# A change to a kernel

A Trainium2 kernel in raw Bass. Each change is traced through the code before it is run; then its result is given, and at the end why.

## The inputs

From the reference program:

~~~python
D_MODEL = 1024
BATCH = 1
SEQ = 512
DEPTH = 1
DEC_BATCH = 1
DEC_SEQ = 512
PAST_LEN = 128
MEM_LEN = 256
MLA_HEADS = 8
QK_NOPE_DIM = 64
QK_ROPE_DIM = 32
V_HEAD_DIM = 64
Q_LORA_RANK = 384
KV_LORA_RANK = 256
MLA_WIDTH = MLA_HEADS * V_HEAD_DIM
FNET_GROUPS = 4
FNET_GROUP_DIM = 128
FNET_WIDTH = FNET_GROUPS * FNET_GROUP_DIM
MIX_WIDTH = MLA_WIDTH + FNET_WIDTH
IN_WIDTH = Q_LORA_RANK + KV_LORA_RANK + QK_ROPE_DIM + FNET_WIDTH
XATTN_HEADS = 4
XATTN_HEAD_DIM = D_MODEL // XATTN_HEADS
D_FF = -(-8 * D_MODEL // (3 * 256)) * 256
ROPE_BASE = 10000.0
Q_BLOCK = 128
NORM_EPS = 1e-6
kernel_name = "hymba_mla_fnet_memory_encoder"
_drawn_inputs = setup_inputs
def setup_inputs(seed: int = 0) -> dict:
    key = jax.random.key(seed)
    ks = jax.random.split(key, 24)
    f32 = jnp.float32
    def w(k, shape, fan_in):
        return jax.random.normal(k, shape, f32) * (fan_in ** -0.5)
    def gain(k, shape):
        return 1.0 + 0.01 * jax.random.normal(k, shape, f32)
    L = DEPTH
    return {
        "x_prompt": jax.random.normal(ks[0], (BATCH, SEQ, D_MODEL), f32),
        "x_sample": jax.random.normal(ks[1], (DEC_BATCH, DEC_SEQ, D_MODEL), f32),
        "mem_prompt": jax.random.normal(ks[2], (BATCH, MEM_LEN, D_MODEL), f32),
        "mem_sample": jax.random.normal(ks[3], (DEC_BATCH, MEM_LEN, D_MODEL), f32),
        "ln_mix_g": gain(ks[4], (L, D_MODEL)),
        "w_in": w(ks[5], (L, D_MODEL, IN_WIDTH), D_MODEL),
        "q_norm_g": gain(ks[6], (L, Q_LORA_RANK)),
        "w_uq": w(ks[7], (L, Q_LORA_RANK, MLA_HEADS * (QK_NOPE_DIM + QK_ROPE_DIM)), Q_LORA_RANK),
        "kv_norm_g": gain(ks[8], (L, KV_LORA_RANK)),
        "w_ukv": w(ks[9], (L, KV_LORA_RANK, MLA_HEADS * (QK_NOPE_DIM + V_HEAD_DIM)), KV_LORA_RANK),
        "w_fnet": w(ks[10], (L, FNET_GROUPS, FNET_GROUP_DIM, FNET_GROUP_DIM), FNET_GROUP_DIM),
        "w_out": w(ks[11], (L, MIX_WIDTH, D_MODEL), MIX_WIDTH),
        "ln_x_g": gain(ks[12], (L, D_MODEL)),
        "mem_norm_g": gain(ks[13], (L, D_MODEL)),
        "w_xq": w(ks[14], (L, D_MODEL, D_MODEL), D_MODEL),
        "w_xkv": w(ks[15], (L, D_MODEL, 2 * D_MODEL), D_MODEL),
        "w_xo": w(ks[16], (L, D_MODEL, D_MODEL), D_MODEL),
        "ln_ffn_g": gain(ks[17], (L, D_MODEL)),
        "w_gate_up": w(ks[18], (L, D_MODEL, 2 * D_FF), D_MODEL),
        "w_down": w(ks[19], (L, D_FF, D_MODEL), D_FF),
        "final_norm_g": gain(ks[20], (D_MODEL,)),
    }
def setup_inputs(seed=0):
    import zlib
    import numpy as np
    out = dict(_drawn_inputs(seed))
    spreads = {}
    factors = {'ln_mix_g': 8.0,
     'q_norm_g': 8.0,
     'kv_norm_g': 8.0,
     'ln_x_g': 8.0,
     'mem_norm_g': 8.0,
     'ln_ffn_g': 8.0,
     'final_norm_g': 5.908}
    for name, (base, spread) in spreads.items():
        noise = np.random.default_rng([zlib.crc32(name.encode()), seed]).standard_normal(out[name].shape)
        drawn = base * np.exp(spread * noise) if base else spread * noise
        out[name] = __import__('jax').numpy.asarray(drawn.astype(out[name].dtype))
    for name, factor in factors.items():
        out[name] = (out[name] * factor).astype(out[name].dtype)
    return out
~~~

## The kernel

This version passes the check below. Parts that the changes do not touch are left out, as marked.

~~~python
from contextlib import ExitStack
import numpy as np
import concourse.bass as bass
from concourse import mybir
F32 = mybir.dt.float32
F32R = mybir.dt.float32r
ALU = mybir.AluOpType
ACT = mybir.ActivationFunctionType
AX = mybir.AxisListType
ds = bass.ds
P = 128
BANK = 512
BANKS = 8
# ... lines 14 to 16 left out
    def __init__(self, sem, per, bias=0):
        self.sem, self.per, self.bias = sem, per, bias
    def at(self, g, n):
        return self.bias + g * self.per + n
# ... lines 21 to 37 left out
def build(nc, x, mem, tables, ln_pair, w_in, q_norm_g, w_uq, kv_norm_g, w_ukv, w_fnet, w_out, ln_x_g,
          mem_norm_g, w_xq, w_xkv, w_xo, w_gate_up, w_down, final_norm_g, y):
    G, S, D = x.shape
    M = mem.shape[1]
    QR, KR = w_uq.shape[0], w_ukv.shape[0]
    FG, FD = w_fnet.shape[0], w_fnet.shape[1]
    FW = FG * FD
    ROPE = w_in.shape[1] - QR - KR - FW
    HALF = ROPE // 2
    HEADS = 8
    DQ = w_uq.shape[1] // HEADS
# ... lines 49 to 54 left out
    T = S // P
    MT = M // P
    KD = D // P
    ZW = QR + KR + ROPE
    ZP = ZW // 2
    CQ, CK = QR // P, KR // P
    QP = HEADS * DQ // 2
    PAIRS = HEADS // 2
# ... lines 63 to 65 left out
    assert (T, FG, DV, ROOT, KD) == (4, 4, 64, T, 8) and DKV == P and FD == P and CHUNKS % 2 == 1
    OUT_ROWS = [(k + PAIRS) % KD for k in range(KD)]
    tiles, pass_end = [], {}
# ... lines 69 to 82 stand in the diff
    for name, count, product in order:
        TEN[name] = tenancies
        tenancies += count
        if product:
            weight, nk, col, n = product
# ... lines 88 to 99 left out
    with ctx:
        nc_base = (nc.sbuf_base + 63) // 64 * 64
        K = 1024
        def at(name, kb, shape, dt=F32):
            return nc.alloc_sbuf_tensor_at(name, shape, dt, offset=nc_base + int(kb * K))
        def sem(name):
            return ctx.enter_context(nc.semaphore(name))
# ... lines 107 to 113 left out
        dft_hi = at("dft_hi", 70, [P, 2, 4, P], F32R)
        dft_lo = at("dft_lo", 74, [P, 2, 4, P], F32R)
        cw_hi = at("cw_hi", 78, [P, FG, 2, P], F32R)
        cw_lo = at("cw_lo", 82, [P, FG, 2, P], F32R)
        act_hi = at("act_hi", 86, [P, KD, S], F32R)
        act_lo = at("act_lo", 102, [P, KD, S], F32R)
        R = 118
        dft_raw = at("dft_raw", R + 77, [P, 2, 4, P])
        chan_raw = at("chan_raw", R + 81, [P, 2, P])
        fnet_raw = at("fnet_raw", R + 82, [P, FG, P])
# ... lines 124 to 145 stand in the diff
        q_st = at("q_st", R + 30, [P, T, DQ])
        v_st = at("v_st", R + 32, [P, 2, T, 2 * DV], F32R)
        qt_hi = at("qt_hi", R + 36, [P, 2, S], F32R)
        qt_lo = at("qt_lo", R + 40, [P, 2, S], F32R)
        kt_hi = at("kt_hi", R + 80, [P, 2, S], F32R)
        kt_lo = at("kt_lo", R + 84, [P, 2, S], F32R)
        prob = at("prob", R + 44, [P, 2, T, S])
# ... lines 153 to 160 left out
        qx_hi = at("qx_hi", R + 32, [P, KD, S], F32R)
# ... lines 162 to 165 left out
        h2_tok = at("h2_tok", R + 44, [P, 2, D])
        m_tok = at("m_tok", R + 64, [P, MT, D])
# ... lines 168 to 183 left out
        ps = ctx.enter_context(nc.psum_tensor("ps", [P, BANKS, BANK], F32))
# ... lines 185 to 188 left out
        rowmax = stats[:, 32:40]
# ... lines 190 to 196 left out
        psum_full = Count(sem("psum_full"), tenancies, 8)
        psum_free = Count(sem("psum_free"), tenancies, 1)
# ... lines 199 to 217 left out
        hi_done = Count(sem("hi_done"), 0)
# ... lines 219 to 223 left out
        fodd_hi = Count(sem("fodd_hi"), FG)
        f_ready = Count(sem("f_ready"), FG)
        c_normed = Count(sem("c_normed"), 2 * T)
        krot = Count(sem("krot"), 6)
        qrot = Count(sem("qrot"), 6 * 2)
        staged = Count(sem("staged"), 2 * HEADS)
# ... lines 230 to 262 left out
        xo_free = Count(sem("xo_free"), 2 * XH)
# ... lines 264 to 272 stand in the diff
        scale = float(DQ) ** -0.5
        xscale = float(XD) ** -0.5
        def wait_tile_used(eng, g, w):
            if w in pass_end:
                eng.wait_ge(psum_full.sem, psum_full.at(g, pass_end[w]))
# ... lines 278 to 282 left out
        def ffn_used(eng, r, m):
# ... lines 284 to 298 left out
            else:
                eng.wait_ge(psum_full.sem, psum_full.at(G, first + (16 if j == 9 else 24) + r * 48))
        def swiglu_parts(i, chunk0, ten0):
# ... lines 302 to 316 stand in the diff
        @block.sync
        def _(sp):
# ... lines 319 to 351 left out
            def load_ffn(n, slot, src, shape3):
                sp.wait_ge(w_ready.sem, w_ready.at(G, n - RING + 1))
                dst = w_raw[:, slot, :]
                if shape3:
                    dst = dst.rearrange("p (s f) -> p s f", s=2)
# ... lines 357 to 382 left out
        def _(pool):
            pool.sem_inc(w_ready.sem, w_ready.bias)
            pool.sem_inc(y_ready.sem, y_ready.bias)
            def sub(out, whole, hi):
                return nc.gpsimd.tensor_tensor(out, whole, hi.bitcast(F32), ALU.subtract)
            def weight_lo(g, w):
                n = tiles[w % NW].shape[1]
# ... lines 390 to 398 stand in the diff
            sub(dft_lo[:], dft_raw[:], dft_hi[:]).then_inc(dft_ready, 1)
            for w in range(RING):
# ... lines 401 to 408 stand in the diff
                cos, sin = rope[:, 0], rope[:, 1]
                for i, (u, v) in enumerate(((a, cos), (b, sin), (b, cos), (a, sin))):
                    nc.gpsimd.tensor_tensor(k_rot[:, i], u, v, ALU.mult).then_inc(krot.sem, 1)
# ... lines 412 to 427 left out
            def head_out(g, h, pair, j, staging):
# ... lines 429 to 433 left out
                    pool.wait_ge(vs_ready.sem, vs_ready.at(g, min(h + 2, HEADS)))
# ... lines 435 to 452 stand in the diff
                    for j in range(2):
# ... lines 454 to 486 left out
        def _(act):
            def copy(out, in_):
                return nc.scalar.activation(out, in_, ACT.Copy)
# ... lines 490 to 496 left out
            def weights_hi(g, name, start=0, stop=None):
                nk = next(p[1] for m, _, p in order if m == name)
                for w in range(W[name] + start, W[name] + (nk if stop is None else stop)):
                    wait_tile_used(act, g, w)
                    weight_hi(g, w + RING)
            def square(g, n, src, junk, col, width):
                if n is not None:
                    act.wait_ge(squares.sem, squares.at(g, n))
                return nc.scalar.activation(junk, src, ACT.Square, scale=float(width) ** -0.5,
                                            accum_out=mean_sq[:, col:col + 1]).then_inc(squares.sem, 1)
            def root(g, n, start, cols):
                act.wait_ge(squares.sem, squares.at(g, n))
                nc.scalar.activation(std[:, start:start + cols], mean_sq[:, start:start + cols], ACT.Sqrt,
                                     bias=eps[:, 0:1]).then_inc(stds.sem, 1)
            def hi_out(g, ten, out, in_):
                act.wait_ge(psum_full.sem, psum_full.at(g, ten + 1))
                copy(out, in_).then_inc(hi_done.sem, 1)
            def bank(ten, n=BANK):
                return ps[:, ten % BANKS, 0:n]
            def tile4(ten):
                return bank(ten).rearrange("p (a b) -> p a b", b=P)
            def transposed_hi(g, name, t, dst, i=None):
                for j in range(2):
                    ten = TEN[name] + (2 * t if i is None else 0) + j
                    hi_out(g, ten, dst[:, 4 * j:4 * j + 4, (t if i is None else i) * P:((t if i is None else i) + 1) * P],
                           tile4(ten))
            def head_qk(g, h, slot):
                for j, dst in enumerate((qt_hi, kt_hi)):
                    act.wait_ge(qk_full.sem, qk_full.at(g, 2 * h + j + 1))
                    copy(dst[0:DQ, slot, :], ps[0:DQ, QK_BANK[j], :]).then_inc(qk_hi.sem, 1)
            def head_value(g, h, slot):
                act.wait_ge(t_full.sem, t_full.at(g, 5 * h - 5))
                copy(v_st[:, slot, :, 0:DV], kv_tok[:, :, ds(h * DKV + NOPE, DV)]).then_inc(vs_hi.sem, 1)
            def head_exp(g, h, slot, tiles=range(T)):
# ... lines 531 to 537 stand in the diff
                act.wait_ge(t_full.sem, t_full.at(g, 5 * h + b + 1))
                copy(pt_hi[:, b, :], ps[:, TV_BANK + (5 * slot + b) % 2, :]).then_inc(pt_hi_done.sem, 1)
            def head_low(g, h, slot):
                act.wait_ge(t_full.sem, t_full.at(g, 5 * h + 5))
                copy(y_low[0:DV, :], ps[DV:2 * DV, TV_BANK + (5 * slot + 4) % 2, :]).then_inc(y_low_done.sem, 1)
# ... lines 543 to 572 left out
            copy(dft_hi[:], dft_raw[:]).then_inc(const_mid, 1)
            for t in range(T):
                act.dma_start(x_res[:, T + t, :], x[1, t * P:(t + 1) * P, :]).then_inc(x1_in, 16)
            with act.Fori(0, G) as g:
                for f in range(KD):
# ... lines 578 to 613 stand in the diff
                with act.Fori(0, LOOPED) as i:
# ... lines 615 to 620 left out
                weights_hi(g, "out0", 0, 4)
                act.wait_ge(mem_in, (g + 1) * (MT + 1) * 16)
                for t in range(MT):
# ... lines 624 to 632 stand in the diff
                    square(g, None, x_res[:, g * T + t, :], junk2[:, t, :], t, D)
                root(g, 3 * T + MT, 0, T)
                for i, name in enumerate(("xk0", "xk1", "xv0", "xv1")):
                    weights_hi(g, name)
                    for f in range(4 if i < 2 else MT):
                        ten = TEN[name] + f
                        if i < 2:
# ... lines 640 to 651 stand in the diff
                        c = (h % 2) * T + t
# ... lines 653 to 656 left out
                def x_prob_t(h):
                    for b in range(MT):
                        act.wait_ge(xt_full.sem, xt_full.at(g, MT * h + b + 1))
                        copy(xpt_hi[:, h % 2, b, :], ps[:, XT_BANK[b], :]).then_inc(xt_hi.sem, 1)
                def x_out(h):
# ... lines 662 to 668 stand in the diff
# ... lines 669 to 734 left out
        def _(dve):
# ... lines 736 to 739 left out
            def sub(out, whole, hi):
                return nc.vector.tensor_tensor(out, whole, hi.bitcast(F32), ALU.subtract)
            def bank(ten, n=BANK):
                return ps[:, ten % BANKS, 0:n]
# ... lines 744 to 755 left out
            def transposed_lo(g, name, t, dst_hi, dst_lo):
                for j in range(2):
                    ten = TEN[name] + j
                    o = (slice(None), slice(4 * j, 4 * j + 4), slice(t * P, (t + 1) * P))
                    lo_out(g, HI[name] + j, ten, dst_lo[o], tile4(ten), dst_hi[o])
# ... lines 761 to 768 left out
            def head_qk(g, h, slot):
                for j, (hi, lo) in enumerate(((qt_hi, qt_lo), (kt_hi, kt_lo))):
                    dve.wait_ge(qk_hi.sem, qk_hi.at(g, 2 * h + j + 1))
                    sub(lo[0:DQ, slot, :], ps[0:DQ, QK_BANK[j], :], hi[0:DQ, slot, :]).then_inc(qk_free.sem, 1)
            def head_max(g, h, slot, half):
# ... lines 774 to 780 stand in the diff
# ... lines 781 to 812 left out
            def rotate_queries(g, i):
                q = q_tok[:, :, i * QP:(i + 1) * QP].rearrange("p t (h d) -> p t h d", d=DQ)
                a, b = q[:, :, :, NOPE:NOPE + HALF], q[:, :, :, NOPE + HALF:DQ]
                cos, sin = (rope[:, j].unsqueeze(2).broadcast_to([P, T, HEADS // 2, HALF]) for j in range(2))
                dve.wait_ge(psum_free.sem, psum_free.at(g, TEN[f"q{i}"] + T))
                for j, (u, v) in enumerate(((a, cos), (b, sin), (b, cos), (a, sin))):
                    nc.vector.tensor_tensor(q_rot[:, j], u, v, ALU.mult).then_inc(qrot.sem, 1)
                dve.wait_ge(qrot.sem, qrot.at(g, 6 * i + 4))
                nc.vector.tensor_tensor(a, q_rot[:, 0], q_rot[:, 1], ALU.subtract).then_inc(qrot.sem, 1)
                nc.vector.tensor_tensor(b, q_rot[:, 2], q_rot[:, 3], ALU.add).then_inc(qrot.sem, 1)
                dve.wait_ge(qrot.sem, qrot.at(g, 6 * i + 6))
# ... lines 824 to 846 left out
            with dve.Fori(0, G) as g:
                def norm_x(g, t, dst, gain, ten_used):
                    if ten_used is not None:
                        dve.wait_ge(psum_full.sem, psum_full.at(g, ten_used))
                    normed(dst, x_res[:, g * T + t, :], t, gain).then_inc(h_ready.sem, 1)
                for f in range(KD):
                    ten = TEN["norm1"] + f
                    lo_out(g, HI["norm1"] + f, ten, act_lo[:, f, :], bank(ten), act_hi[:, f, :])
                for c in range(FG):
# ... lines 856 to 870 stand in the diff
                    if c >= 2:
                        dve.wait_ge(f_ready.sem, f_ready.at(g, c - 1))
                    cs, fo = tile4(ten + 1), f_odd[:, c % 2]
                    nc.vector.tensor_copy(o1[:], cs[:, 2:4, :]).then_inc(o1_copied.sem, 1)
                    dve.wait_ge(o1_copied.sem, o1_copied.at(g, c + 1))
                    nc.vector.tensor_tensor(fo[:, 0, :], cs[:, 0, :], o1[:, 1, :], ALU.subtract)
                    nc.vector.tensor_tensor(fo[:, 1, :], cs[:, 1, :], o1[:, 0, :], ALU.add)
                    nc.vector.tensor_tensor(fo[:, 2, :], cs[:, 0, :], o1[:, 1, :], ALU.add)
# ... lines 879 to 916 stand in the diff
# ... lines 917 to 930 left out
                        lo_out(g, HI["mem"] + 2 * t + j, ten, mt_lo[o], tile4(ten), mt_hi[o])
# ... lines 932 to 935 left out
                for i, name in enumerate(("xk0", "xk1", "xv0", "xv1")):
# ... lines 937 to 939 left out
                    for f in range(4 if i < 2 else MT):
                        ten = TEN[name] + f
                        if i < 2:
                            lo_out(g, HI[name] + f, ten, kx_lo[:, 4 * i + f, :], bank(ten, M), kx_hi[:, 4 * i + f, :])
# ... lines 944 to 954 stand in the diff
                        dve.wait_ge(xs_full.sem, xs_full.at(g, 2 * h + p + 1))
                        nc.vector.tensor_reduce(rowmax[:, (h % 2) * T + 2 * p:(h % 2) * T + 2 * p + 2],
                                                ps[:, XS_BANK[h % 2 * 2 + p], :].rearrange("p (a b) -> p a b", b=M),
                                                AX.X, ALU.max).then_inc(xmaxed.sem, 1)
                    dve.wait_ge(xmaxed.sem, xmaxed.at(g, 2 * h + 2))
                    nc.vector.tensor_scalar(negmax[:, o], rowmax[:, o], -xscale, None, ALU.mult).then_inc(xnegated.sem, 1)
# ... lines 961 to 969 left out
                def x_prob_t(h):
                    for b in range(MT):
                        dve.wait_ge(xt_hi.sem, xt_hi.at(g, MT * h + b + 1))
                        sub(xpt_lo[:, h % 2, b, :], ps[:, XT_BANK[b], :], xpt_hi[:, h % 2, b, :]).then_inc(xt_free.sem, 1)
                def x_out(h):
                    for d in range(2):
                        dve.wait_ge(xo_hi.sem, xo_hi.at(g, 2 * h + d + 1))
                        sub(act_lo[:, 2 * h + d, :], ps[:, XO_BANK[d], :], act_hi[:, 2 * h + d, :]).then_inc(xo_free.sem, 1)
# ... lines 978 to 983 stand in the diff
# ... lines 984 to 1035 left out
        def _(pe):
# ... lines 1037 to 1039 left out
            def three(out, s_hi, s_lo, m_hi, m_lo, start, stop):
                nc.tensor.matmul(out, s_hi, m_hi, start=start, stop=False)
                nc.tensor.matmul(out, s_hi, m_lo, start=False, stop=False)
                return nc.tensor.matmul(out, s_lo, m_hi, start=False, stop=stop)
            def bank(ten, n=BANK):
                return ps[:, ten % BANKS, 0:n]
            def claim(g, ten):
                pe.wait_ge(psum_free.sem, psum_free.at(g, max(ten - BANKS + 1, 0)))
            def by_tokens(g, name, s_hi, s_lo, count, rows=None, before=None):
                nk, n = next((p[1], p[3]) for m, _, p in order if m == name)
# ... lines 1050 to 1057 stand in the diff
                            claim(g, TEN[name] + t)
                        o = slice(t * P, (t + 1) * P)
                        r = rows[k] if rows else k
                        last = three(bank(TEN[name] + t, n), s_hi[:, r, o], s_lo[:, r, o], w_hi[:, s, 0:n],
                                     w_lo[:, s, 0:n], k == 0, k == nk - 1)
                        if k == nk - 1:
# ... lines 1064 to 1074 stand in the diff
                        if k == 0:
# ... lines 1076 to 1083 left out
            def transpose_tokens(g, ten0, h_count, src):
                pe.wait_ge(h_ready.sem, h_ready.at(g, h_count))
                for j in range(2):
                    claim(g, ten0 + j)
                    for i in range(4):
                        o = slice((4 * j + i) * P, (4 * j + i + 1) * P)
                        last = nc.tensor.transpose(ps[:, (ten0 + j) % BANKS, i * P:(i + 1) * P], src[:, o], ident[:])
                    last.then_inc(psum_full.sem, 1)
# ... lines 1092 to 1105 left out
            def head_transposes(g, h):
                pe.wait_ge(staged.sem, staged.at(g, 2 * h + 2))
                for j, src in enumerate((q_st, k_st)):
                    pe.wait_ge(qk_free.sem, qk_free.at(g, 2 * h + j - 1))
                    for t in range(T):
                        last = nc.tensor.transpose(ps[0:DQ, QK_BANK[j], t * P:(t + 1) * P], src[:, t, :], ident[:])
                    last.then_inc(qk_full.sem, 1)
            def head_scores(g, h, slot, half):
                pe.wait_ge(qk_free.sem, qk_free.at(g, 2 * h + 2))
# ... lines 1115 to 1121 stand in the diff
                pe.wait_ge(prob_ready.sem, prob_ready.at(g, T * h + T))
# ... lines 1123 to 1135 left out
                last.then_inc(t_full.sem, 1)
# ... lines 1137 to 1148 stand in the diff
                            last = three(ps[:, ten % BANKS, i * 2 * P:(i + 1) * 2 * P], v_hi[:, c, o], v_lo[:, c, o],
                                         cw_hi[:, c].rearrange("p a d -> p (a d)"),
                                         cw_lo[:, c].rearrange("p a d -> p (a d)"), True, True)
                        last.then_inc(psum_full.sem, 1)
# ... lines 1153 to 1172 stand in the diff
                    for t in range(T):
# ... lines 1174 to 1187 stand in the diff
                def head_slot(g, h, slot, scores=True, qk=True):
# ... lines 1189 to 1202 left out
                    head_slot(g, h, h % 2, scores=h + 1 < HEADS, qk=h + 2 < HEADS)
# ... lines 1204 to 1224 stand in the diff
                    for p in range(2):
# ... lines 1226 to 1241 left out
                def x_out(h):
                    pe.wait_ge(xt_free.sem, xt_free.at(g, MT * h + MT))
                    for d in range(2):
                        if h >= 1:
                            pe.wait_ge(xo_free.sem, xo_free.at(g, 2 * (h - 1) + d + 1))
                        o = slice(h * XD + d * P, h * XD + (d + 1) * P)
                        for b in range(MT):
# ... lines 1249 to 1256 stand in the diff
                        x_scores(h + 2)
                    x_out(h)
                pe.wait_ge(xexps.sem, xexps.at(g, T * XH))
# ... lines 1260 to 1266 stand in the diff
                    m = GU * b + k
                    s = m % RING
                    pe.wait_ge(w_ready.sem, w_ready.at(G, m + 1))
                    pe.wait_ge(psum_free.sem, psum_free.at(G, NORM3[b] + k + 1))
# ... lines 1271 to 1329 left out
def kernel(**inputs):
# ... lines 1331 to 1336 left out
    G, S, D = arrays["x"].shape
# ... lines 1338 to 1351 left out
~~~

## The check

Each version is built for the chip and then run in the instruction-level simulator with its race detector on. The run must end, and the outputs must be finite and agree with the reference within bounds. A version can fail by a data race, a semaphore race, a deadlock, NaN or inf, wrong values, a read of memory that it has not written, or a refusal by the build. The simulator fills memory that was never written with NaN and refuses most reads of bytes that still belong to an earlier tile.

## Change 1, to the kernel above

~~~diff
--- before.py
+++ after.py
@@ -69,14 +69,16 @@
     W = {}
     TEN = {}
     order = [("norm1", 2 * T, None), ("u", 4, (w_in, KD, ZW, BANK)),
-             ("z0", T, (w_in, KD, 0, ZP)), ("z1", T, (w_in, KD, ZP, ZP)),
-             ("fourier", 12, None), ("c", CQ + CK, None),
-             ("q0", T, (w_uq, CQ, 0, QP)), ("q1", T, (w_uq, CQ, QP, QP)),
+             ("chan01", 4, None), ("z0", T, (w_in, KD, 0, ZP)),
+             ("chan23", 4, None), ("z1", T, (w_in, KD, ZP, ZP)),
+             ("positions", FG, None), ("c", CQ + CK, None),
+             ("q0", T, (w_uq, CQ, 0, QP)),
              ("kv0", T, (w_ukv, CK, 0, BANK)), ("kv1", T, (w_ukv, CK, BANK, BANK)),
+             ("q1", T, (w_uq, CQ, QP, QP)),
              ("out0", T, (w_out, KD, 0, BANK)), ("mem", 2 * MT, None), ("out1", T, (w_out, KD, BANK, BANK)),
              ("xk0", 4, (w_xkv, KD, 0, BANK)), ("n2t0", 2, None), ("xk1", 4, (w_xkv, KD, BANK, BANK)),
-             ("n2t1", 2, None), ("xv0", MT, (w_xkv, KD, D, BANK)), ("n2t2", 2, None),
-             ("xv1", MT, (w_xkv, KD, D + BANK, BANK)), ("n2t3", 2, None),
+             ("n2t1", 2, None), ("xv0", MT, (w_xkv, KD, D, BANK)), ("n2t2", 2, None), ("n2t3", 2, None),
+             ("xv1", MT, (w_xkv, KD, D + BANK, BANK)),
              ("xq0", 4, (w_xq, KD, 0, BANK)), ("xq1", 4, (w_xq, KD, BANK, BANK)),
              ("xo0", T, (w_xo, KD, 0, BANK)), ("xo1", T, (w_xo, KD, BANK, BANK))]
     tenancies = 0
@@ -124,22 +126,22 @@
         junk1 = at("junk1", R + 0, [P, T, D])
         gain_n = at("gain_n", R + 32, [P, D])
         h_tok = at("h_tok", R + 40, [P, T, D])
-        c_junk = at("c_junk", R + 64, [P, QR])
+        c_junk = at("c_junk", R + 70, [P, QR])
         u_t = at("u_t", R + 0, [P, FG, S])
         v_f = at("v_f", R + 8, [P, FG, S])
         v_hi = at("v_hi", R + 16, [P, FG, S], F32R)
         v_lo = at("v_lo", R + 24, [P, FG, S], F32R)
-        f_hi = at("f_hi", R + 32, [P, 2, 4, 2, P], F32R)
-        f_lo = at("f_lo", R + 40, [P, 2, 4, 2, P], F32R)
-        f_odd = at("f_odd", R + 52, [P, 2, 4, P])
-        o1 = at("o1", R + 48, [P, 2, P])
-        u_odd = at("u_odd", R + 49, [P, S // 2])
+        f_hi = at("f_hi", R + 32, [P, FG, 4, 2, P], F32R)
+        f_lo = at("f_lo", R + 48, [P, FG, 4, 2, P], F32R)
+        f_odd = at("f_odd", R + 64, [P, 2, 4, P])
+        o1 = at("o1", R + 68, [P, 2, P])
+        u_odd = at("u_odd", R + 69, [P, S // 2])
         z = at("z", R + 76, [P, T, ZW])
         c_gain = at("c_gain", R + 86.5, [P, QR + KR])
-        c_hi = at("c_hi", R + 30, [P, CQ + CK, S], F32R)
-        c_lo = at("c_lo", R + 40, [P, CQ + CK, S], F32R)
-        k_rot = at("k_rot", R + 51, [P, 4, T, HALF])
-        q_rot = at("q_rot", R + 56, [P, 4, T, HEADS // 2, HALF])
+        c_hi = at("c_hi", R + 44, [P, CQ + CK, S], F32R)
+        c_lo = at("c_lo", R + 54, [P, CQ + CK, S], F32R)
+        k_rot = at("k_rot", R + 72, [P, 4, T, HALF])
+        q_rot = at("q_rot", R + 64, [P, 4, T, HEADS // 2, HALF])
         q_tok = at("q_tok", R + 0, [P, T, HEADS * DQ])
         kv_tok = at("kv_tok", R + 12, [P, T, HEADS * DKV])
         k_st = at("k_st", R + 28.5, [P, T, DQ])
@@ -264,9 +266,9 @@
         out_sent = sem("out_sent")
         HI = {}
         n = 0
-        for name, count in (("norm1", 2 * T), ("fourier", 2 * FG), ("c", CQ + CK), ("mem", 2 * MT), ("xk0", 4),
-                            ("n2t0", 2), ("xk1", 4), ("n2t1", 2), ("xv0", MT), ("n2t2", 2), ("xv1", MT),
-                            ("n2t3", 2), ("xq0", 4), ("xq1", 4)):
+        for name, count in (("norm1", 2 * T), ("chan01", 2), ("chan23", 2), ("positions", FG), ("c", CQ + CK),
+                            ("mem", 2 * MT), ("xk0", 4), ("n2t0", 2), ("xk1", 4), ("n2t1", 2), ("xv0", MT),
+                            ("n2t2", 2), ("n2t3", 2), ("xv1", MT), ("xq0", 4), ("xq1", 4)):
             HI[name] = n
             n += count
         hi_done.per = n
@@ -302,15 +304,15 @@
             if chunk0:
                 return FIRST[i // 2] + 2 * (i % 2), i % 2, i // 2
             return ten0 + 2 * i, i // G, i % G
-        FA = [0, 2, 5, 8]
-        FB = [4, 7, 10, 11]
+        FA = [TEN["chan01"], TEN["chan01"] + 2, TEN["chan23"], TEN["chan23"] + 2]
+        FB = [TEN["positions"] + c for c in range(FG)]
         XS_BANK = [(TEN["xo0"] + i) % BANKS for i in range(4)]
         XT_BANK = [(TEN["xo0"] + i) % BANKS for i in (4, 5)]
         XO_BANK = [(TEN["xo0"] + i) % BANKS for i in (6, 7)]
         QK_BANK = (0, 7)
-        TV_BANK = 1
-        S_BANK = 3
-        assert TEN["out0"] % BANKS == 5
+        S_BANK = (5, 6, 1, 2)
+        TV_BANK = 3
+        assert TEN["out0"] % BANKS == TEN["kv1"] % BANKS == TEN["xq0"] % BANKS == TEN["xo0"] % BANKS == 5
         LOOPED = (HEADS - 4) // 2
         K1 = [0, 2, 1, 3]
         block = ctx.enter_context(nc.Block())
@@ -390,9 +392,9 @@
                 s = w % RING
                 pool.wait_ge(w_hi_done.sem, w_hi_done.at(g, w + 1))
                 sub(w_lo[:, s, 0:n], w_raw[:, s, 0:n], w_hi[:, s, 0:n]).then_inc(w_ready.sem, 1)
-            def weights_lo(g, name):
+            def weights_lo(g, name, start=0, stop=None):
                 nk = next(p[1] for m, _, p in order if m == name)
-                for w in range(W[name], W[name] + nk):
+                for w in range(W[name] + start, W[name] + (nk if stop is None else stop)):
                     weight_lo(g, w + RING)
             pool.wait_ge(eps_set, 1)
             pool.wait_ge(const_mid, 1)
@@ -401,8 +403,8 @@
                 weight_lo(0, w)
             def odd_lo(g, c):
                 pool.wait_ge(fodd_hi.sem, fodd_hi.at(g, c + 1))
-                sub(f_lo[:, c % 2, 2:4].rearrange("p k r c -> p (k r) c"), f_odd[:, c % 2],
-                    f_hi[:, c % 2, 2:4].rearrange("p k r c -> p (k r) c")).then_inc(f_ready.sem, 1)
+                sub(f_lo[:, c, 2:4].rearrange("p k r c -> p (k r) c"), f_odd[:, c % 2],
+                    f_hi[:, c, 2:4].rearrange("p k r c -> p (k r) c")).then_inc(f_ready.sem, 1)
             def rotate_key(g):
                 pool.wait_ge(psum_free.sem, psum_free.at(g, TEN["z1"] + T))
                 a, b = z[:, :, QR + KR:QR + KR + HALF], z[:, :, QR + KR + HALF:ZW]
@@ -435,18 +437,24 @@
                 sub(act_lo[o, pair, :], y_sum[o, :], act_hi[o, pair, :]).then_inc(y_ready.sem, 1)
                 pool.wait_ge(y_ready.sem, y_ready.at(g, h + 1))
             with pool.Fori(0, G) as g:
-                for name in ("u", "z0", "z1"):
-                    weights_lo(g, name)
-                for c in range(FG):
-                    odd_lo(g, c)
+                weights_lo(g, "u")
+                for i in range(2):
+                    weights_lo(g, f"z{i}", 0, 4)
+                    odd_lo(g, 2 * i)
+                    weights_lo(g, f"z{i}", 4, 6)
+                    odd_lo(g, 2 * i + 1)
+                    weights_lo(g, f"z{i}", 6, 8)
                 rotate_key(g)
-                for name in ("q0", "q1", "kv0", "kv1"):
-                    weights_lo(g, name)
-                pool.wait_ge(psum_free.sem, psum_free.at(g, TEN["kv1"] + T))
+                weights_lo(g, "q0")
+                weights_lo(g, "kv0")
+                pool.wait_ge(psum_free.sem, psum_free.at(g, TEN["kv0"] + T))
                 stage(g, 0)
+                weights_lo(g, "kv1")
                 value_lo(g, 0, 0)
+                weights_lo(g, "q1")
                 stage(g, 1)
                 stage(g, 2)
+                pool.wait_ge(qrot.sem, qrot.at(g, 12))
                 stage(g, 3)
                 value_lo(g, 1, 1)
                 with pool.Fori(0, LOOPED) as i:
@@ -531,7 +539,7 @@
                 for t in tiles:
                     if t % 2 == 0:
                         act.wait_ge(negated.sem, negated.at(g, 2 * h + t // 2 + 1))
-                    nc.scalar.activation(prob[:, slot, t, :], ps[:, S_BANK + t, :], ACT.Exp,
+                    nc.scalar.activation(prob[:, slot, t, :], ps[:, S_BANK[t], :], ACT.Exp,
                                          bias=negmax[:, slot * T + t:slot * T + t + 1], scale=scale,
                                          accum_out=rowsum[:, slot * T + t:slot * T + t + 1]).then_inc(exps.sem, 1)
             def head_prob_t(g, h, slot, b):
@@ -578,36 +586,41 @@
                     hi_out(g, TEN["norm1"] + f, act_hi[:, f, :], bank(TEN["norm1"] + f))
                 weights_hi(g, "u")
                 for c in range(FG):
-                    weights_hi(g, "z0", 2 * c, 2 * c + 1)
                     act.wait_ge(v_ready_f.sem, v_ready_f.at(g, c + 1))
                     copy(v_hi[:, c, :], v_f[:, c, :]).then_inc(v_hi_done.sem, 1)
-                    weights_hi(g, "z0", 2 * c + 1, 2 * c + 2)
-                weights_hi(g, "z1")
+                    weights_hi(g, "z0", c, c + 1)
                 def fourier_in(c):
-                    ten = TEN["fourier"] + FA[c]
-                    hi_out(g, ten, f_hi[:, c % 2, 0:2].rearrange("p k r c -> p (k r c)"), bank(ten))
+                    ten = FA[c]
+                    hi_out(g, ten, f_hi[:, c, 0:2].rearrange("p k r c -> p (k r c)"), bank(ten))
                     act.wait_ge(psum_free.sem, psum_free.at(g, ten + 2))
-                    copy(f_hi[:, c % 2, 2:4].rearrange("p k r c -> p (k r) c"), f_odd[:, c % 2]).then_inc(fodd_hi.sem, 1)
+                    copy(f_hi[:, c, 2:4].rearrange("p k r c -> p (k r) c"), f_odd[:, c % 2]).then_inc(fodd_hi.sem, 1)
                 def fourier_out(c):
-                    ten = TEN["fourier"] + FB[c]
+                    ten = FB[c]
                     hi_out(g, ten, act_hi[:, 4 + c, :].rearrange("p (n k) -> p k n", k=ROOT),
                            tile4(ten))
+                for i in range(2):
+                    if i == 1:
+                        weights_hi(g, "z1", 0, 4)
+                    fourier_in(2 * i)
+                    weights_hi(g, f"z{i}", 4, 6)
+                    fourier_in(2 * i + 1)
+                    weights_hi(g, f"z{i}", 6, 8)
+                act.wait_ge(psum_free.sem, psum_free.at(g, TEN["z1"] + T))
+                for t in range(T):
+                    square(g, 2 * t, z[:, t, 0:QR], c_junk[:, 0:QR], t, QR)
+                    square(g, 2 * t + 1, z[:, t, QR:QR + KR], c_junk[:, 0:KR], T + t, KR)
+                root(g, 2 * T, 0, 2 * T)
                 for c in range(FG):
-                    fourier_in(c)
-                    square(g, 2 * c, z[:, c, 0:QR], c_junk[:, 0:QR], c, QR)
-                    square(g, 2 * c + 1, z[:, c, QR:QR + KR], c_junk[:, 0:KR], T + c, KR)
-                    if c == FG - 1:
-                        root(g, 2 * T, 0, 2 * T)
-                    if c >= 1:
-                        fourier_out(c - 1)
-                fourier_out(FG - 1)
+                    fourier_out(c)
                 for f in range(CQ + CK):
                     hi_out(g, TEN["c"] + f, c_hi[:, f, :], bank(TEN["c"] + f))
-                for name in ("q0", "q1", "kv0", "kv1"):
+                for name in ("q0", "kv0", "kv1"):
                     weights_hi(g, name)
-                act.wait_ge(psum_free.sem, psum_free.at(g, TEN["kv1"] + T))
+                act.wait_ge(psum_free.sem, psum_free.at(g, TEN["kv0"] + T))
                 head_value(g, 0, 0)
+                weights_hi(g, "q1", 0, CK)
                 head_qk(g, 0, 0)
+                weights_hi(g, "q1", CK, CQ)
                 head_qk(g, 1, 1)
                 head_exp(g, 0, 0)
                 head_slot(g, 0, 0, 0, first=True)
@@ -624,9 +637,10 @@
                     square(g, None, m_tok[:, t, :], junk2[:, t, :], t, D)
                 root(g, 2 * T + MT, 0, MT)
                 weights_hi(g, "out0", 4, KD)
+                weights_hi(g, "out1", 0, 2)
                 for t in range(MT):
                     transposed_hi(g, "mem", t, mt_hi)
-                weights_hi(g, "out1")
+                weights_hi(g, "out1", 2, KD)
                 act.wait_ge(psum_free.sem, psum_free.at(g, TEN["out1"] + T))
                 copy(stats[:, 25:26], eps)
                 for t in range(T):
@@ -640,12 +654,11 @@
                             hi_out(g, ten, kx_hi[:, 4 * i + f, :], bank(ten, M))
                         else:
                             hi_out(g, ten, vx_hi[:, f, (i - 2) * BANK:(i - 1) * BANK], bank(ten))
-                    transposed_hi(g, f"n2t{i}", i, act_hi, i)
-                for i in range(2):
-                    weights_hi(g, f"xq{i}")
-                    for f in range(4):
-                        ten = TEN[f"xq{i}"] + f
-                        hi_out(g, ten, qx_hi[:, 4 * i + f, :], bank(ten))
+                    for t in ((i,), (i,), (2, 3), ())[i]:
+                        transposed_hi(g, f"n2t{t}", t, act_hi, t)
+                weights_hi(g, "xq0")
+                for f in range(4):
+                    hi_out(g, TEN["xq0"] + f, qx_hi[:, f, :], bank(TEN["xq0"] + f))
                 def x_exp(h):
                     act.wait_ge(xnegated.sem, xnegated.at(g, h + 1))
                     for t in range(T):
@@ -662,7 +675,11 @@
                     for d in range(2):
                         act.wait_ge(xo_full.sem, xo_full.at(g, 2 * h + d + 1))
                         copy(act_hi[:, 2 * h + d, :], ps[:, XO_BANK[d], :]).then_inc(xo_hi.sem, 1)
+                weights_hi(g, "xq1", 0, 4)
                 x_exp(0)
+                weights_hi(g, "xq1", 4, KD)
+                for f in range(4):
+                    hi_out(g, TEN["xq1"] + f, qx_hi[:, 4 + f, :], bank(TEN["xq1"] + f))
                 for h in range(XH):
                     x_prob_t(h)
                     if h >= 1:
@@ -774,7 +791,7 @@
                 o = slice(slot * T + 2 * half, slot * T + 2 * half + 2)
                 for t in range(2 * half, 2 * half + 2):
                     dve.wait_ge(s_full.sem, s_full.at(g, T * h + t + 1))
-                    nc.vector.reduce_max(rowmax[:, slot * T + t:slot * T + t + 1], ps[:, S_BANK + t, :],
+                    nc.vector.reduce_max(rowmax[:, slot * T + t:slot * T + t + 1], ps[:, S_BANK[t], :],
                                          AX.X).then_inc(maxed.sem, 1)
                 dve.wait_ge(maxed.sem, maxed.at(g, T * h + 2 * half + 2))
                 nc.vector.tensor_scalar(negmax[:, o], rowmax[:, o], -scale, None, ALU.mult).then_inc(negated.sem, 1)
@@ -856,15 +873,10 @@
                     butterflies(g, c)
                 for c in range(FG):
                     butterflies_lo(g, c)
-                for i in range(2):
-                    for t in range(T):
-                        ten = TEN[f"z{i}"] + t
-                        dve.wait_ge(psum_full.sem, psum_full.at(g, ten + 1))
-                        nc.vector.tensor_copy(z[:, t, i * ZP:(i + 1) * ZP], bank(ten, ZP)).then_inc(psum_free.sem, 1)
                 def fourier_in(c):
-                    ten = TEN["fourier"] + FA[c]
-                    o = (slice(None), c % 2, slice(0, 2))
-                    dve.wait_ge(hi_done.sem, hi_done.at(g, HI["fourier"] + (0 if c == 0 else 2 * c - 1) + 1))
+                    ten = FA[c]
+                    o = (slice(None), c, slice(0, 2))
+                    dve.wait_ge(hi_done.sem, hi_done.at(g, HI["chan01"] + c + 1))
                     sub(f_lo[o].rearrange("p k r c -> p (k r c)"), bank(ten),
                         f_hi[o].rearrange("p k r c -> p (k r c)")).then_inc(psum_free.sem, 1)
                     dve.wait_ge(psum_full.sem, psum_full.at(g, ten + 2))
@@ -879,38 +891,44 @@
                     nc.vector.tensor_tensor(fo[:, 3, :], cs[:, 1, :], o1[:, 0, :],
                                             ALU.subtract).then_inc(psum_free.sem, 1)
                 def fourier_out(c):
-                    ten = TEN["fourier"] + FB[c]
-                    n = HI["fourier"] + (2 * c + 2 if c < FG - 1 else 2 * c + 1)
+                    ten = FB[c]
+                    n = HI["positions"] + c
                     lo_out(g, n, ten, act_lo[:, 4 + c, :].rearrange("p (n k) -> p k n", k=ROOT), tile4(ten),
                            act_hi[:, 4 + c, :].rearrange("p (n k) -> p k n", k=ROOT))
-                for c in range(FG):
-                    fourier_in(c)
-                    if c >= 1:
-                        fourier_out(c - 1)
+                for i in range(2):
+                    fourier_in(2 * i)
+                    fourier_in(2 * i + 1)
+                    for t in range(T):
+                        ten = TEN[f"z{i}"] + t
+                        dve.wait_ge(psum_full.sem, psum_full.at(g, ten + 1))
+                        nc.vector.tensor_copy(z[:, t, i * ZP:(i + 1) * ZP], bank(ten, ZP)).then_inc(psum_free.sem, 1)
+                fourier_out(0)
+                fourier_out(1)
                 dve.wait_ge(cgain_in, (g + 1) * 32)
                 invert(g, 0, 2 * T)
                 for t in range(T):
                     a, b = z[:, t, 0:QR], z[:, t, QR:QR + KR]
                     normed(a, a, t, c_gain[:, 0:QR]).then_inc(c_normed.sem, 1)
                     normed(b, b, T + t, c_gain[:, QR:QR + KR]).then_inc(c_normed.sem, 1)
-                fourier_out(FG - 1)
+                fourier_out(2)
+                fourier_out(3)
                 for f in range(CQ + CK):
                     lo_out(g, HI["c"] + f, TEN["c"] + f, c_lo[:, f, :], bank(TEN["c"] + f), c_hi[:, f, :])
-                for i in range(2):
+                def latents_out(name, dst, i, n):
                     for t in range(T):
-                        ten = TEN[f"q{i}"] + t
+                        ten = TEN[name] + t
                         dve.wait_ge(psum_full.sem, psum_full.at(g, ten + 1))
-                        nc.vector.tensor_copy(q_tok[:, t, i * QP:(i + 1) * QP], bank(ten, QP)).then_inc(psum_free.sem, 1)
-                    rotate_queries(g, i)
-                for i in range(2):
-                    for t in range(T):
-                        ten = TEN[f"kv{i}"] + t
-                        dve.wait_ge(psum_full.sem, psum_full.at(g, ten + 1))
-                        nc.vector.tensor_copy(kv_tok[:, t, i * BANK:(i + 1) * BANK], bank(ten)).then_inc(psum_free.sem, 1)
+                        nc.vector.tensor_copy(dst[:, t, i * n:(i + 1) * n], bank(ten, n)).then_inc(psum_free.sem, 1)
+                latents_out("q0", q_tok, 0, QP)
+                rotate_queries(g, 0)
+                latents_out("kv0", kv_tok, 0, BANK)
+                latents_out("kv1", kv_tok, 1, BANK)
                 head_qk(g, 0, 0)
+                latents_out("q1", q_tok, 1, QP)
                 head_max(g, 0, 0, 0)
                 head_max(g, 0, 0, 1)
                 head_qk(g, 1, 1)
+                rotate_queries(g, 1)
                 head_normalise(g, 0, 0)
                 head_slot(g, 0, 0, first=True)
                 with dve.Fori(0, LOOPED) as i:
@@ -944,11 +962,13 @@
                         else:
                             o = (slice(None), f, slice((i - 2) * BANK, (i - 1) * BANK))
                             lo_out(g, HI[name] + f, ten, vx_lo[o], bank(ten), vx_hi[o])
-                    transposed_lo(g, f"n2t{i}", i, act_hi, act_lo)
-                for i in range(2):
+                    for t in ((i,), (i,), (2, 3), ())[i]:
+                        transposed_lo(g, f"n2t{t}", t, act_hi, act_lo)
+                def x_queries(i):
                     for f in range(4):
                         ten = TEN[f"xq{i}"] + f
                         lo_out(g, HI[f"xq{i}"] + f, ten, qx_lo[:, 4 * i + f, :], bank(ten), qx_hi[:, 4 * i + f, :])
+                x_queries(0)
                 def x_scores(h):
                     o = slice((h % 2) * T, (h % 2) * T + T)
                     for p in range(2):
@@ -978,6 +998,7 @@
                 x_scores(0)
                 x_scores(1)
                 x_normalise(0)
+                x_queries(1)
                 for h in range(XH):
                     x_prob_t(h)
                     if h >= 1:
@@ -1050,8 +1071,8 @@
                 for k in range(nk):
                     w = W[name] + k
                     s = w % RING
-                    if before and k == before[0]:
-                        before[1]()
+                    if before and k in before:
+                        before[k]()
                     pe.wait_ge(w_ready.sem, w_ready.at(g, w + 1))
                     for t in range(count):
                         if k == 0:
@@ -1064,11 +1085,13 @@
                             last.then_inc(psum_full.sem, 1)
                     if k < nk - 1:
                         last.then_inc(w_used.sem, 1)
-            def by_features(g, name, m_hi, m_lo, n, split=None):
+            def by_features(g, name, m_hi, m_lo, n, split=None, before=None):
                 for k in range(KD):
                     w = W[name] + k
                     s = w % RING
                     pe.wait_ge(w_ready.sem, w_ready.at(g, w + 1))
+                    if before and k in before:
+                        before[k]()
                     if split is not None:
                         pe.wait_ge(psum_free.sem, psum_free.at(g, split + k + 1))
                     for f in range(4):
@@ -1115,7 +1138,7 @@
                 for t in range(2 * half, 2 * half + 2):
                     pe.wait_ge(exps.sem, exps.at(g, T * (h - 1) + t + 1))
                     o = slice(t * P, (t + 1) * P)
-                    three(ps[:, S_BANK + t, :], qt_hi[0:DQ, slot, o], qt_lo[0:DQ, slot, o],
+                    three(ps[:, S_BANK[t], :], qt_hi[0:DQ, slot, o], qt_lo[0:DQ, slot, o],
                           kt_hi[0:DQ, slot, :], kt_lo[0:DQ, slot, :],
                           True, True).then_inc(s_full.sem, 1)
             def head_probs(g, h, slot, half):
@@ -1137,12 +1160,10 @@
             with pe.Fori(0, G) as g:
                 transpose_features(g, TEN["norm1"], 0, h_tok)
                 by_features(g, "u", act_hi, act_lo, S, split=TEN["norm1"])
-                by_tokens(g, "z0", act_hi, act_lo, T)
-                by_tokens(g, "z1", act_hi, act_lo, T)
                 def fourier_channels(c):
                     pe.wait_ge(v_ready.sem, v_ready.at(g, c + 1))
                     for b in range(2):
-                        ten = TEN["fourier"] + FA[c] + b
+                        ten = FA[c] + b
                         claim(g, ten)
                         for i in range(2):
                             o = slice((2 * b + i) * P, (2 * b + i + 1) * P)
@@ -1153,20 +1174,21 @@
                 def fourier_positions(c):
                     pe.wait_ge(dft_ready, 1)
                     pe.wait_ge(f_ready.sem, f_ready.at(g, c + 1))
-                    ten = TEN["fourier"] + FB[c]
+                    ten = FB[c]
                     claim(g, ten)
-                    pe.wait_ge(psum_free.sem, psum_free.at(g, TEN["fourier"] + FA[c] + 1))
+                    pe.wait_ge(psum_free.sem, psum_free.at(g, FA[c] + 1))
                     for k in range(ROOT):
                         for a in range(2):
-                            last = three(ps[:, ten % BANKS, K1[k] * P:(K1[k] + 1) * P], f_hi[:, c % 2, k, a, :],
-                                         f_lo[:, c % 2, k, a, :], dft_hi[:, a, k, :], dft_lo[:, a, k, :],
+                            last = three(ps[:, ten % BANKS, K1[k] * P:(K1[k] + 1) * P], f_hi[:, c, k, a, :],
+                                         f_lo[:, c, k, a, :], dft_hi[:, a, k, :], dft_lo[:, a, k, :],
                                          a == 0, a == 1)
                     last.then_inc(psum_full.sem, 1)
+                by_tokens(g, "z0", act_hi, act_lo, T, before={3: lambda: fourier_channels(0),
+                                                              5: lambda: fourier_channels(1)})
+                by_tokens(g, "z1", act_hi, act_lo, T, before={3: lambda: fourier_channels(2),
+                                                              5: lambda: fourier_channels(3)})
                 for c in range(FG):
-                    fourier_channels(c)
-                    if c >= 1:
-                        fourier_positions(c - 1)
-                fourier_positions(FG - 1)
+                    fourier_positions(c)
                 pe.wait_ge(c_normed.sem, c_normed.at(g, 2 * T))
                 for f in range(CQ + CK):
                     claim(g, TEN["c"] + f)
@@ -1174,14 +1196,18 @@
                         last = nc.tensor.transpose(ps[:, (TEN["c"] + f) % BANKS, t * P:(t + 1) * P],
                                                    z[:, t, f * P:(f + 1) * P], ident[:])
                     last.then_inc(psum_full.sem, 1)
-                pe.wait_ge(psum_free.sem, psum_free.at(g, TEN["c"] + CQ + CK))
-                for i in range(2):
-                    by_tokens(g, f"q{i}", c_hi, c_lo, T)
-                for i in range(2):
-                    by_tokens(g, f"kv{i}", c_hi[:, CQ:CQ + CK, :], c_lo[:, CQ:CQ + CK, :], T)
-                pe.wait_ge(psum_free.sem, psum_free.at(g, TEN["kv1"] + T))
-                head_transposes(g, 0)
+                def split(f):
+                    return lambda: pe.wait_ge(psum_free.sem, psum_free.at(g, TEN["c"] + f + 1))
+                def head_0():
+                    pe.wait_ge(psum_free.sem, psum_free.at(g, TEN["kv1"] + T))
+                    head_transposes(g, 0)
+                by_tokens(g, "q0", c_hi, c_lo, T, before={f: split(f) for f in range(CQ)})
+                by_tokens(g, "kv0", c_hi[:, CQ:CQ + CK, :], c_lo[:, CQ:CQ + CK, :], T,
+                          before={f: split(CQ + f) for f in range(CK)})
+                by_tokens(g, "kv1", c_hi[:, CQ:CQ + CK, :], c_lo[:, CQ:CQ + CK, :], T)
+                by_tokens(g, "q1", c_hi, c_lo, T, before={CQ - 1: head_0})
                 head_scores(g, 0, 0, 0)
+                pe.wait_ge(psum_free.sem, psum_free.at(g, TEN["q1"] + T))
                 head_scores(g, 0, 0, 1)
                 head_transposes(g, 1)
                 head_scores(g, 1, 1, 0)
@@ -1204,21 +1230,21 @@
                 def heads_done():
                     pe.wait_ge(t_free.sem, t_free.at(g, 5 * HEADS))
                     pe.wait_ge(y_ready.sem, y_ready.at(g, HEADS))
-                by_tokens(g, "out0", act_hi, act_lo, T, OUT_ROWS, before=(PAIRS, heads_done))
-                for t in range(MT):
-                    transpose_tokens(g, TEN["mem"] + 2 * t, t + 1, m_tok[:, t, :])
-                by_tokens(g, "out1", act_hi, act_lo, T, OUT_ROWS)
+                by_tokens(g, "out0", act_hi, act_lo, T, OUT_ROWS, before={PAIRS: heads_done})
+                def memory():
+                    for t in range(MT):
+                        transpose_tokens(g, TEN["mem"] + 2 * t, t + 1, m_tok[:, t, :])
+                by_tokens(g, "out1", act_hi, act_lo, T, OUT_ROWS, before={2: memory})
                 pe.wait_ge(psum_free.sem, psum_free.at(g, TEN["mem"] + 2 * MT))
                 for i, name in enumerate(("xk0", "xk1", "xv0", "xv1")):
                     if i < 2:
                         by_features(g, name, mt_hi, mt_lo, M)
                     else:
                         by_tokens(g, name, mt_hi, mt_lo, MT)
-                    transpose_tokens(g, TEN[f"n2t{i}"], MT + i + 1, h2_tok[:, i % 2, :])
+                    for t in ((i,), (i,), (2, 3), ())[i]:
+                        transpose_tokens(g, TEN[f"n2t{t}"], MT + t + 1, h2_tok[:, t % 2, :])
                 pe.wait_ge(psum_free.sem, psum_free.at(g, TEN["n2t3"] + 2))
-                for i in range(2):
-                    by_features(g, f"xq{i}", act_hi, act_lo, S)
-                pe.wait_ge(psum_free.sem, psum_free.at(g, TEN["xq1"] + 4))
+                by_features(g, "xq0", act_hi, act_lo, S)
                 def x_scores(h):
                     if h >= 2:
                         pe.wait_ge(xexps.sem, xexps.at(g, T * (h - 1)))
@@ -1249,8 +1275,12 @@
                             last = three(ps[:, XO_BANK[d], :], vx_hi[:, b, o], vx_lo[:, b, o], xpt_hi[:, h % 2, b, :],
                                          xpt_lo[:, h % 2, b, :], b == 0, b == MT - 1)
                         last.then_inc(xo_full.sem, 1)
-                x_scores(0)
-                x_scores(1)
+                def first_scores():
+                    pe.wait_ge(psum_free.sem, psum_free.at(g, TEN["xq0"] + 4))
+                    x_scores(0)
+                    x_scores(1)
+                by_features(g, "xq1", act_hi, act_lo, S, before={4: first_scores})
+                pe.wait_ge(psum_free.sem, psum_free.at(g, TEN["xq1"] + 4))
                 for h in range(XH):
                     x_prob_t(h)
                     if h + 2 < XH:
@@ -1260,7 +1290,7 @@
                 pe.wait_ge(xo_free.sem, xo_free.at(g, 2 * (XH - 1)))
                 def heads_out():
                     pe.wait_ge(xo_free.sem, xo_free.at(g, 2 * XH))
-                by_tokens(g, "xo0", act_hi, act_lo, T, before=(KD - 2, heads_out))
+                by_tokens(g, "xo0", act_hi, act_lo, T, before={KD - 2: heads_out})
                 by_tokens(g, "xo1", act_hi, act_lo, T)
             def first_chunk(b):
                 for k in range(GU):
~~~

### Trace

1. The hunks, in order.
 - `order`: "fourier" (12) becomes chan01, chan23 and positions. q1 moves after kv1, n2t3 moves before xv1.
 - SBUF map: f_hi, f_lo, f_odd, o1, u_odd, c_junk, c_hi, c_lo, k_rot, q_rot.
 - `HI`, `FA`, `FB`, `S_BANK=(5,6,1,2)`, `TV_BANK=3`, and a new assert.
 - Pool: `weights_lo` with ranges, odd_lo between z weights, stage(0) earlier, a qrot wait of 12.
 - ACT: the matching order of weights, fourier_in/out, squares, q1, out1, n2t and xq1.
 - DVE: z copies interleaved, `latents_out`, a late `rotate_queries(g, 1)`, n2t, `x_queries`.
 - PE: `before` is a dict in both product helpers; channels run inside z0/z1, head_0 inside q1, memory inside out1, first_scores inside xq1.

2. Tenancies: norm1 0-7, u 8-11, chan01 12-15, z0 16-19, chan23 20-23, z1 24-27, positions 28-31, c 32-36, q0 37-40, kv0 41-44, kv1 45-48, q1 49-52, out0 53-56, mem 57-60, out1 61-64, xk0 65-68, n2t0 69-70, xk1 71-74, n2t1 75-76, xv0 77-78, n2t2 79-80, n2t3 81-82, xv1 83-84, xq0 85-88, xq1 89-92, xo0 93-96. Modulo 8, kv1, out0, xq0 and xo0 all give 5, so the assert holds. The count of tenancies is unchanged, since 4+4+4 = 12.

3. Do the completion counts keep that order? z0 claims banks 0-3 at k=0 and increments `psum_full` only at k=7; channels 0 and 1 finish 12-15 inside, before 16-19. DVE frees 12-15 in `fourier_in`, then z0. Claim 19 asks for 12 frees, which is u done. Claim 27 asks for 20, which is z0 done. Claim 31 asks for 24, which is chan23 done. Claim 36 asks for 29, position 0 freed. `HI` has chan01 and chan23 adjacent, so `HI["chan01"] + c + 1` is right for c=0..3. The numbers agree.

4. Can the interleaving lock in z0? ACT reaches z0 tile 3 after all four v_hi copies. PE's k=3 needs `v_ready` 1, which DVE gives from v_hi 0. ACT then runs fourier_in(0), which needs `psum_full` 13 and `psum_free` 14, neither of which waits for k=5. Channels 1 need v_ready 2 only. Pool takes four z0 tiles, then `fodd_hi` 1, in ACT's order. For c=2, DVE waits `f_ready` 1, already given by odd_lo(0). z1 repeats this after z0 is copied out. No cycle.

5. Bytes from R. f_hi has 4·4·2·128·4 = 16 KiB, 32-48; f_lo 48-64; f_odd 64-68; o1 68-69; u_odd 69-70; c_junk 70-71.5; k_rot 72-73; z 76-86.5. None overlap each other. c_hi 44-54 and c_lo 54-64 lie over f_hi[3] and f_lo; their first writes wait for `psum_full` 33, after positions 28-31 on PE, and the Trainium skill's TensorE page says matmuls complete in program order. q_rot 64-68 lies over f_odd; its write follows q0, hence PE's f_ready 4 wait. That closes it.

6. Is c_hi overwritten while q1 is still running? stage(0) writes q_st at 30 and k_st at 28.5; head_value writes v_st at 32-36; head_qk writes qt 36-44 and kt 80-88. All lie below 44 or above 64. `prob` slot 0 at 44-52 does overlap c_hi, but head_exp(0) needs `negated`, from `s_full`, from PE scores behind q1's last matmul. The old c_hi at 30 would have collided; the new one does not.

7. kt over z: PE's c transposes are earlier, and rotate_key precedes stage(0) on Pool, with `staged` before PE's transposes. QP = 384 is four heads and BANK = 512 is four heads of 128, so stage(0..3) reads only q0 and kv0 columns. DVE frees kv0 (count 45) after rotate_queries(0) has ended with its qrot wait. Heads 4 and up are staged after `qrot.at(g, 12)`.

8. Does that wait lock? rotate_queries(1) follows head_qk(1), which needs stage(1); stage(1) and stage(2) precede the wait. PE's transposes(1) needs staged 4, not stage(3). ACT issues q1 tiles 0-1, head_qk(0), then tile 2; PE has incremented `w_used` for k=0 and 1 before head_0 at k=2. It advances.

9. Head banks: at head_0, kv1's frees (49) cover banks 0 and 7. q1 holds 1-4. Scores half 0 use 5,6 (kv1 freed); half 1 uses 1,2 behind `TEN["q1"] + T` = 53. TV uses 3,4, also after that. At out0, banks 5,6 last held head 7's scores, and PE has waited `prob_ready` for head 7. Bank users are disjoint.

10. Does ordinary q0 start too early? `split(f)` waits 33, 34, 35 before rows 0-2 and 36, 37 before kv0's rows. kv1 and q1 reuse rows already covered. Claim 40 needs 33, claim 44 needs 37. Rows are complete before use.

11. memory at out1 k=2: claim 64 needs 57, out0 freed. mem uses banks 1-4, after heads_done. ACT does out1 tiles 0-1 first, which PE has used before k=2. `psum_full` gives 57-60, then 61-64. DVE's out0, mem and out1 order is partly left out, but tenancy order is unchanged.

12. n2t3: PE needs `h_ready` MT+4 right after n2t2. DVE's norm of token tile 3 stands in left-out lines inside its i loop; only the buffer reuse (tile 1 transposed, at i=1) limits it. The printed lines show no conflict; its exact place cannot be checked.

13. first_scores at xq1 k=4 waits `psum_free` 89. Heads 0 and 1 need qx features 0-3, all from xq0. XS banks are 5,6,7,0; xq1 holds 1-4; XT 1,2 and XO 3,4 come after 93 frees. ACT: xq1 tiles 0-3, x_exp(0), tiles 4-7; DVE: scores 0 and 1, normalise 0, queries 1. PE never waits for normalise before finishing xq1. x_out rewrites act_hi only after xq1. No lock.

14. m_tok at 64-72 now shares bytes with q_rot and f_odd; its DMA's wait is left out. PE and ACT use m_tok only after the heads, but an early prefetch would race. No printed line shows one.

15. Forecast: the riskiest new access is the overlap of prob with c_hi while q1 runs, closed by `negated` through `s_full`. The remaining risk lies in the left-out waits for m_tok and the norm of tile 3. A pass is expected.

Verdict before the run: it passes the check (chance of passing: 77 in 100).

### Result

The version passed the check.

## Why change 1 passed

A near version failed with a data race:

~~~text
RaceCondition: Single-core race (core 0)
READ(c_hi_80) without proper synchronization with prior op WRITE(q_st_87) which is Pool instruction #53, but this READ is only synchronized with Pool instructions through #48.
Prior Instruction I-1098 :  PL TensorCopy out=[dt.float32@q_st_87_set:[[384, 128], [1, 384]]] in=[dt.float32@q_tok_84_set:[[3072, 128], [768, 4], [1, 96]]]  update:S[staged]++1
[cut]
~~~

From that version to this one:

~~~diff
--- before.py
+++ after.py
@@ -139,8 +139,8 @@
         z = at("z", R + 76, [P, T, ZW])
         c_gain = at("c_gain", R + 86.5, [P, QR + KR])
-        c_hi = at("c_hi", R + 30, [P, CQ + CK, S], F32R)
-        c_lo = at("c_lo", R + 40, [P, CQ + CK, S], F32R)
+        c_hi = at("c_hi", R + 44, [P, CQ + CK, S], F32R)
+        c_lo = at("c_lo", R + 54, [P, CQ + CK, S], F32R)
         k_rot = at("k_rot", R + 72, [P, 4, T, HALF])
-        q_rot = at("q_rot", R + 56, [P, 4, T, HEADS // 2, HALF])
+        q_rot = at("q_rot", R + 64, [P, 4, T, HEADS // 2, HALF])
         q_tok = at("q_tok", R + 0, [P, T, HEADS * DQ])
         kv_tok = at("kv_tok", R + 12, [P, T, HEADS * DKV])
~~~

The easiest place to break is the latent operand `c_hi`. The change moves `q1` behind `kv1`, while Pool's `stage(g, 0)` now waits only for `psum_free` at `TEN["kv0"] + T`, count 45. So Pool can write `q_st`, R+30 to R+31.5 KiB, while PE still reads `c_hi` for `q1`.

In the near version `c_hi` covers R+30 to R+40, and its row 0 (R+30 to R+32) contains `q_st`. The message names exactly this pair: a READ of `c_hi_80` against Pool's WRITE of `q_st_87`, with the Pool write not covered by what the reader was synchronized with.

Here `c_hi = at("c_hi", R + 44, ...)` covers 44 to 54 and `c_lo` 54 to 64, with `q_rot` moved to 64 to 68. `k_st`, `q_st`, `v_st`, `qt_hi` and `qt_lo` end at 44; `kt_hi` starts at 80. `prob`, from 44, does overlap, but `head_exp` waits `negated`, which follows `s_full` from PE scores issued after `q1`. The Trainium skill states that matmuls complete in program order.

In the kernel before the change the old address was safe: `q1` preceded `kv1`, and staging waited for `TEN["kv1"] + T`. The deciding rule, that overlapping bytes need an ordered reader and writer, is shown by the message.

The trace in hindsight. The forecast was right. Step 6 decided it: it set `q_st` against `q1`'s late reads, placed `c_hi` above 44 and said "The old c_hi at 30 would have collided", which the near run shows. It also closed the `prob` overlap through `negated`. Steps 12 and 14 rested on left-out lines: the place of the norm of token tile 3, and the wait before the `m_tok` load over `q_rot` and `f_odd`. The pass settles both for the simulator; neither is shown for the chip. Step 11 also left part of DVE's order unseen.

To carry over. When a product is moved later and staging for the next phase is released earlier, compare the byte range of the product's operand with every buffer that the staging writes, and find the wait for each overlap that remains.
